# A change to a kernel

A Trainium2 kernel in Tile. Each change is traced through the code before it is run; then its result is given, and at the end why.

## The inputs

From the reference program:

~~~python
D_MODEL = 1024
BATCH = 1
SEQ = 256
DEPTH = 2
HEAD_DIM = 64
A_HEADS = 4
IDX_HEADS = 8
IDX_DIM = 64
DSA_TOPK_MAX = 256
DSA_IDX_SCALE = (IDX_HEADS ** -0.5) * (IDX_DIM ** -0.5)
B_HEADS = 4
MOBA_BLOCK = 256
MOBA_TOPK = 3
MOBA_Q_CHUNK = 64
C_HEADS = 8
Q_BLOCK = 128
D_FF = 2816
ROPE_THETA = 10000.0
RMS_EPS = 1e-6
A_WIDTH = A_HEADS * HEAD_DIM
B_WIDTH = B_HEADS * HEAD_DIM
C_WIDTH = C_HEADS * HEAD_DIM
MIX_WIDTH = A_WIDTH + B_WIDTH + C_WIDTH
IN_SIZES = (A_WIDTH, HEAD_DIM, HEAD_DIM, IDX_HEADS * IDX_DIM, IDX_DIM, IDX_HEADS,
            B_WIDTH, B_WIDTH, B_WIDTH,
            C_WIDTH, C_WIDTH, C_WIDTH, C_HEADS, C_WIDTH)
IN_WIDTH = sum(IN_SIZES)
kernel_name = "hybrid_dsa_moba_fox_macaron"
_drawn_inputs = setup_inputs
def setup_inputs(seed: int = 0) -> dict:
    key = jax.random.key(seed)
    ks = jax.random.split(key, 24)
    def w(k, shape, fan_in):
        return jax.random.normal(k, shape, jnp.float32) * (fan_in ** -0.5)
    def gain(k, shape):
        return 1.0 + 0.05 * jax.random.normal(k, shape, jnp.float32)
    return {
        "x": jax.random.normal(ks[0], (BATCH, SEQ, D_MODEL), jnp.float32),
        "ffn1_norm": gain(ks[1], (DEPTH, D_MODEL)),
        "ffn1_w_gate": w(ks[2], (DEPTH, D_MODEL, D_FF), D_MODEL),
        "ffn1_w_up": w(ks[3], (DEPTH, D_MODEL, D_FF), D_MODEL),
        "ffn1_w_down": w(ks[4], (DEPTH, D_FF, D_MODEL), D_FF),
        "mix_norm": gain(ks[5], (DEPTH, D_MODEL)),
        "w_in": w(ks[6], (DEPTH, D_MODEL, IN_WIDTH), D_MODEL),
        "forget_bias": jax.random.uniform(ks[7], (DEPTH, C_HEADS), jnp.float32, 1.0, 4.0),
        "a_q_norm": gain(ks[8], (DEPTH, HEAD_DIM)),
        "a_k_norm": gain(ks[9], (DEPTH, HEAD_DIM)),
        "b_q_norm": gain(ks[10], (DEPTH, HEAD_DIM)),
        "b_k_norm": gain(ks[11], (DEPTH, HEAD_DIM)),
        "c_q_norm": gain(ks[12], (DEPTH, HEAD_DIM)),
        "c_k_norm": gain(ks[13], (DEPTH, HEAD_DIM)),
        "w_out": w(ks[14], (DEPTH, MIX_WIDTH, D_MODEL), MIX_WIDTH),
        "ffn2_norm": gain(ks[15], (DEPTH, D_MODEL)),
        "ffn2_w_gate": w(ks[16], (DEPTH, D_MODEL, D_FF), D_MODEL),
        "ffn2_w_up": w(ks[17], (DEPTH, D_MODEL, D_FF), D_MODEL),
        "ffn2_w_down": w(ks[18], (DEPTH, D_FF, D_MODEL), D_FF),
    }
def setup_inputs(seed=0):
    import zlib
    import numpy as np
    out = dict(_drawn_inputs(seed))
    spreads = {}
    factors = {'a_q_norm': 6.051,
     'a_k_norm': 5.381,
     'b_q_norm': 6.539,
     'b_k_norm': 7.018,
     'c_q_norm': 6.051,
     'c_k_norm': 5.632}
    for name, (base, spread) in spreads.items():
        noise = np.random.default_rng([zlib.crc32(name.encode()), seed]).standard_normal(out[name].shape)
        drawn = base * np.exp(spread * noise) if base else spread * noise
        out[name] = __import__('jax').numpy.asarray(drawn.astype(out[name].dtype))
    for name, factor in factors.items():
        out[name] = (out[name] * factor).astype(out[name].dtype)
    return out
~~~

## The kernel

This version passes the check below. Parts that the changes do not touch are left out, as marked.

~~~python
import itertools
from contextlib import ExitStack
import numpy as np
import concourse.bass as bass
import concourse.tile as tile
from concourse import mybir
from concourse._compat import with_exitstack
F32 = mybir.dt.float32
F32R = mybir.dt.float32r
I32 = mybir.dt.int32
AF = mybir.ActivationFunctionType
ALU = mybir.AluOpType
AX = mybir.AxisListType
PSUM = bass.MemoryType.PSUM
P = 128
S = 256
D = 1024
KT = D // P
DFF = 2816
NF = DFF // P
DEPTH = 2
HD = 64
TOPK = 64
EPS = 1e-6
NEG = -1e30
IDX_SCALE = (8 ** -0.5) * (64 ** -0.5)
RSQRT_MAGIC = 1597463007.0 - (1 << 22) - (1 << 30)
RAW_BUFS = 5
SPLIT_BUFS = 8
HID_BUFS = 6
DOWN_LAG = 4
OUT_TAIL = 3
AC_ORDER = """
# ... lines 34 to 37 left out
HALVES_AHEAD = 2
WARM = 6
BRIDGE = 3
B_TURN, A_ROPE, B_STEP, A_ROOT, A_TURN, SUMS_STEP, MASK_STEP = 18.5, 19.1, 20, 24, 26.8, 25.3, 28.4
CHUNKS = [
# ... lines 43 to 51 left out
OUT_ORDER = [2, 3, 0, 1, 4, 5, 6, 7]
class Weights:
    def __init__(self, tc, raw_pool, split_pool):
        self.nc = tc.nc
        self.raw_pool, self.split_pool = raw_pool, split_pool
        self.raws, self.units = [], []
        self.raw_tiles, self.split_tiles, self.srcs = {}, {}, {}
        self.left = []
        self.by_hand = 0
        self.n_dma = self.n_raw_done = self.n_split = self.n_low = self.n_used = 0
    def add_raw(self, shape, parts):
        self.raws.append((shape, parts))
        self.left.append(0)
        return len(self.raws) - 1
    def add_unit(self, raw, view, n, shape):
        self.units.append((raw, view, n, shape))
        self.left[raw] += 1
    def issue(self):
        while self.n_dma < len(self.raws) and self.n_dma < self.n_raw_done + RAW_BUFS:
            shape, parts = self.raws[self.n_dma]
            n = shape[0] * shape[1]
            t = self.raw_pool.tile([P, 2048], F32, name="raw", tag="raw")
            self.raw_tiles[self.n_dma] = t[:, :n].rearrange("p (a b) -> p a b", a=shape[0])
            if self.n_dma >= self.by_hand:
                for i in range(len(parts)):
                    self.load(self.n_dma, i)
            self.n_dma += 1
    def load(self, raw, i):
        at, src = self.raws[raw][1][i]
        self.nc.sync.dma_start(self.raw_tiles[raw][at], src)
    def pump(self, count=1, low=None):
        for _ in range(count):
            if self.n_split - self.n_used >= SPLIT_BUFS - 1:
                return
            if self.n_split < len(self.units):
                self.high()
            if self.n_low < self.n_split - (self.n_split < len(self.units)):
                self.low(low)
    def high_tiles(self):
        raw, view, n, shape = self.units[self.n_split]
        src = view(self.raw_tiles[raw])
        h = self.split_pool.tile([P, 1024], F32R, name="wh", tag="wh")
        l = self.split_pool.tile([P, 1024], F32R, name="wl", tag="wl")
        hv = h[:, :n].rearrange("p (a b) -> p a b", a=shape)
        lv = l[:, :n].rearrange("p (a b) -> p a b", a=shape)
        self.split_tiles[self.n_split] = (hv, lv)
        self.srcs[self.n_split] = src
        self.n_split += 1
        return src, hv, lv
    def high(self):
        src, hv, _ = self.high_tiles()
        self.nc.scalar.copy(hv, src)
    def low(self, engine=None):
        hv, lv = self.split_tiles[self.n_low]
        (engine or self.nc.vector).tensor_tensor(lv, self.srcs[self.n_low], hv.bitcast(F32), op=ALU.subtract)
        self.low_done()
    def low_done(self):
        del self.srcs[self.n_low]
        raw = self.units[self.n_low][0]
        self.n_low += 1
        self.left[raw] -= 1
        if self.left[raw] == 0:
            self.n_raw_done += 1
            self.issue()
    def take(self):
        while self.n_low <= self.n_used:
            self.low()
        r = self.split_tiles.pop(self.n_used)
        self.n_used += 1
        return r
@with_exitstack
def kernel_body(ctx: ExitStack, tc: tile.TileContext, x, ffn1_norm, ffn1_w_gate, ffn1_w_up, ffn1_w_down,
# ... lines 124 to 126 left out
    cp = ctx.enter_context(tc.tile_pool(name="cp", bufs=1))
    raw_pool = ctx.enter_context(tc.tile_pool(name="raw", bufs=RAW_BUFS))
    split_pool = ctx.enter_context(tc.tile_pool(name="split", bufs=SPLIT_BUFS))
    xp = ctx.enter_context(tc.tile_pool(name="xp", bufs=1))
    hp = ctx.enter_context(tc.tile_pool(name="hp", bufs=HID_BUFS))
    tp = ctx.enter_context(tc.tile_pool(name="tp", bufs=9))
    sm = ctx.enter_context(tc.tile_pool(name="sm", bufs=4))
    at = ctx.enter_context(tc.tile_pool(name="at", bufs=1))
    pp = ctx.enter_context(tc.tile_pool(name="pp", bufs=4))
    dram = ctx.enter_context(tc.tile_pool(name="dram", bufs=1, space=bass.MemoryType.DRAM))
    psum = ctx.enter_context(tc.tile_pool(name="psum", bufs=4, space=PSUM))
    ctx.enter_context(tc.manual_schedule())
    V, A, G, T = nc.vector, nc.scalar, nc.gpsimd, nc.tensor
    def bank(tag):
        return psum.tile([P, 512], F32, name="ps_" + tag, tag=tag)
    def tmp(n):
        return tp.tile([P, 512], F32, name="tmp", tag="tmp")[:, :n]
    trunk = xp.tile([P, 2, D], F32, name="trunk")
    cst = cp.tile([P, 512], F32, name="cst")
    ident = cp.tile([P, P], F32, name="ident")
    rows, more_rows = tmp(P)[:16], tmp(P)[:32]
    gT = cp.tile([P, 48], F32, name="gT")
    def load_gains(to, g, eng):
        eng.dma_start(to, g.rearrange("l (k p) -> (l k) p", p=P))
    def turn_gains():
        ps = bank("gu")
        T.transpose(ps[:, :16], rows, ident[:16, :16])
        V.tensor_copy(gT[:, 0:16], ps[:, :16])
    ones = cp.tile([P, P], F32, name="ones")
    G.memset(ones, 1.0)
    minus_half = cp.tile([P, 32], F32, name="minus_half")
    G.memset(minus_half, -0.5)
    G.affine_select(out=ident, in_=ones, pattern=[[-1, P]], compare_op=ALU.is_equal, fill=0.0, base=0,
                    channel_multiplier=1)
    def load_x(mp):
        cols = slice(256 * mp, 256 * mp + 256)
        nc.sync.dma_start(trunk[:, :, cols], x[0].rearrange("(t p) d -> p t d", p=P)[:, :, cols])
    load_x(0)
    load_gains(rows, ffn1_norm, nc.scalar)
    A.activation(tmp(P), ones, AF.Exp)
    def head_gains(l):
        gb = cp.tile([P, 6, HD], F32, name="gb", tag="gb")
        for i, g in enumerate((a_q_norm, a_k_norm, b_q_norm, b_k_norm, c_q_norm, c_k_norm)):
            nc.sync.dma_start(gb[:, i], bass.AP(tensor=g.tensor, offset=g.offset + l * HD, ap=[[0, P], [1, HD]]))
        return gb
    W = Weights(tc, raw_pool, split_pool)
    def add_ffn(wg, wu, wd, first=False):
        gsrc, usrc, dsrc = (w.rearrange("(k p) c -> p k c", p=P) for w in (wg, wu, wd))
        rid = {}
        def half(kind, i):
            j = i // 2
            if (kind, j) not in rid:
                if kind == "d":
                    rid[kind, j] = W.add_raw((2, D), [(np.s_[:], dsrc[:, 2 * j:2 * j + 2, :])])
                else:
                    src = gsrc if kind == "g" else usrc
                    src = src[:, :, 256 * j:256 * j + 256]
                    cuts = [np.s_[:]]
                    if first and j < 2:
                        cuts = ([np.s_[:, 0:2], np.s_[:, 2:4], np.s_[:, 4:8]],
                                [np.s_[:, :, 0:P], np.s_[:, :, P:2 * P]])[j]
                    rid[kind, j] = W.add_raw((KT, 256), [(c, src[c]) for c in cuts])
            o = i % 2
            if kind == "d":
                W.add_unit(rid[kind, j], lambda r, o=o: r[:, o:o + 1, :], D, 1)
            elif first and j == 0:
                W.add_unit(rid[kind, j], lambda r, o=o: r[:, 4 * o:4 * o + 4], D, 4)
            else:
                W.add_unit(rid[kind, j], lambda r, o=o: r[:, :, o * P:(o + 1) * P], D, KT)
        for f in range(NF):
            half("g", f)
            half("u", f)
            if f == NF - 1:
                half("d", f - 1 - DOWN_LAG)
            if DOWN_LAG <= f != NF - 2:
                half("d", f - DOWN_LAG)
        for k in range(NF - DOWN_LAG, NF):
            half("d", k)
    def add_mixer(wi, wo):
        isrc = wi.rearrange("(k p) c -> p k c", p=P)
        osrc = wo.rearrange("(k p) c -> p k c", p=P)
        for _, cols in CHUNKS:
            n = sum(c[1] for c in cols)
            for hf in range(2):
                r = W.add_raw((4, n), [(np.s_[:, :, o:o + w], isrc[:, 4 * hf:4 * hf + 4, c:c + w])
                                       for c, w, o in cols])
                for i in range(2):
                    W.add_unit(r, lambda r, i=i: r[:, 2 * i:2 * i + 2, :], 2 * n, 2)
        for j in range(0, 8, 2):
            k0 = OUT_ORDER[j]
            r = W.add_raw((2, D), [(np.s_[:], osrc[:, k0:k0 + 2, :])])
            for i in range(2):
                W.add_unit(r, lambda r, i=i: r[:, i:i + 1, :], D, 1)
    for l in range(DEPTH):
        add_ffn(ffn1_w_gate[l], ffn1_w_up[l], ffn1_w_down[l], l == 0)
        add_mixer(w_in[l], w_out[l])
        add_ffn(ffn2_w_gate[l], ffn2_w_up[l], ffn2_w_down[l])
    W.by_hand = 4
    W.n_raw_done -= RAW_BUFS - 4
    W.issue()
    for m in range(2):
        if m:
            load_x(m)
        for i in range(2):
            W.load(i, m)
    for mp in range(2, 4):
        load_x(mp)
    for i in range(2):
        W.load(i, 2)
    load_gains(more_rows[0:16], mix_norm, nc.sync)
    load_gains(more_rows[16:32], ffn2_norm, nc.sync)
    for m in range(2):
        for i in range(2):
            W.load(2 + i, m)
    W.n_raw_done += RAW_BUFS - 4
    W.issue()
    fb = cp.tile([P, DEPTH, 8], F32, name="fb")
    def load_small():
        nc.sync.dma_start(cst, const)
        nc.sync.dma_start(fb, bass.AP(tensor=forget_bias.tensor, offset=forget_bias.offset,
                                      ap=[[0, P], [8, DEPTH], [1, 8]]))
    tri = cst[:, 0:128]
    future = cst[:, 128:256]
    cs = cst[:, 256:512].rearrange("p (t c) -> p t c", t=2)
    causal = cp.tile([P, 3 * P], F32, name="causal")
    cq = [at.tile([P, 8, HD], F32, name=f"cq{t}", tag=f"cq{t}") for t in range(2)]
    ck = [at.tile([P, 8, HD], F32, name=f"ck{t}", tag=f"ck{t}") for t in range(2)]
    va = [at.tile([P, 8, 65], F32, name=f"va{t}", tag=f"va{t}") for t in range(2)]
    vA = [at.tile([P, HD], F32, name=f"vA{t}", tag=f"vA{t}") for t in range(2)]
    vB = [at.tile([P, 4, HD], F32, name=f"vB{t}", tag=f"vB{t}") for t in range(2)]
    for t in range(2):
        G.memset(va[t][:, :, 64:65], 1.0)
    def mm(o, l, r, start, stop):
        T.matmul(o, l, r, start=start, stop=stop, skip_group_check=True)
    def mm3(o, lhs, rhs, start, stop):
        mm(o, lhs[0], rhs[0], start, False)
        mm(o, lhs[0], rhs[1], False, False)
        mm(o, lhs[1], rhs[0], False, stop)
    def rsqrt(dst, src, per, n, tag):
        y = sm.tile([P, 32], F32, name="y_" + tag, tag="y_" + tag, bufs=1)[:, :n]
        V.tensor_scalar(dst, src, per, EPS, op0=ALU.mult, op1=ALU.add)
        G.tensor_tensor(y, dst, minus_half[:, :n], op=ALU.pow)
        return y
    class Norm:
        def __init__(self, which, l):
            self.col = 16 * which + 8 * l
            self.x = xp.tile([P, KT, 2, S], F32R, name="xhl", tag="xhl")
            self.h, self.l = self.x[:, :, 0], self.x[:, :, 1]
            self.ss = sm.tile([P, 4], F32, name="ss4", tag="ss4")
        def high(self, m, src):
            A.activation(self.h[:, m], src, AF.Copy, scale=gT[:, self.col + m:self.col + m + 1])
        def low(self, m, src):
            V.scalar_tensor_tensor(self.l[:, m], src, gT[:, self.col + m:self.col + m + 1],
                                   self.h[:, m].bitcast(F32), op0=ALU.mult, op1=ALU.subtract)
        def turn(self, mp):
            ps = bank("acc").rearrange("p (m s) -> p m s", m=2)
            for t in range(2):
                for i in range(2):
                    T.transpose(ps[:, i, t * P:(t + 1) * P], trunk[:, t, (2 * mp + i) * P:(2 * mp + i + 1) * P], ident)
            return ps
        def half(self, c):
            ps = [self.turn(2 * c + i) for i in range(2)]
            srcs = [(4 * c + i, ps[i // 2][:, i % 2]) for i in range(4)]
            for m, src in srcs:
                self.high(m, src)
            for m, src in srcs:
                self.low(m, src)
            for t in range(2):
                self.squares(t, c)
        def squares(self, t, c):
            A.activation(tmp(512), trunk[:, t, 512 * c:512 * c + 512], AF.Square,
                         accum_out=self.ss[:, 2 * c + t:2 * c + t + 1])
        def sums(self):
            a = sm.tile([P, 2], F32, name="msq", tag="msq")
            V.tensor_tensor(a, self.ss[:, 0:2], self.ss[:, 2:4], op=ALU.add)
            self.r = rsqrt(a, a, 1.0 / D, 2, "n")
        def broadcast(self, more=False):
            ps = bank("acc")
            for t in range(2):
                T.transpose(ps[:, t * P:(t + 1) * P], self.r[:, t:t + 1].to_broadcast([P, P]), ident)
            if more:
                T.transpose(ps[:, S:S + 32], more_rows, ident[:32, :32])
            self.rb = xp.tile([P, S], F32, name="rb", tag="rb")
            A.copy(self.rb, ps[:, :S])
            if more:
                A.copy(gT[:, 16:48], ps[:, S:S + 32])
    def tokens(o, q, hid, w, start, stop, cols=slice(0, 512)):
        t, c = q % 2, q // 2
        mm3(o, [h[:, t * P:(t + 1) * P] for h in hid], [v[:, 0, 512 * c + cols.start:512 * c + cols.stop] for v in w],
            start, stop)
    def residual(q, ps, factor, cols=slice(0, 512)):
        t, c = q % 2, q // 2
        d = trunk[:, t, 512 * c + cols.start:512 * c + cols.stop]
        V.scalar_tensor_tensor(d, ps, factor, d, op0=ALU.mult, op1=ALU.add)
        return d
    def ffn(norm, nxt, aside=None, first=False):
        hid = {}
        def down(k):
            w = W.take()
            for q in range(4):
                tokens(acc[q], q, hid[k], w, k == 0, False)
            del hid[k]
        def finish(ks):
            ws = [(k, W.take()) for k in ks]
            dst = out[0].rearrange("(t p) d -> p t d", p=P)
            for q in range(4):
                for c in ((0, 512),) if q < 3 else ((0, 256), (256, 512)):
                    c = slice(*c)
                    o = bank("gu")[:, :S] if c.start else acc[q][:, c]
                    if c.start:
                        residual(q, acc[q][:, c], 0.25, c)
                    for k, w in ws:
                        tokens(o, q, hid[k], w, c.start > 0 and k == ks[0], k == ks[-1], c)
                    d = residual(q, o, 0.25, c)
                    at = 512 * (q // 2) + c.start
                    nc.sync.dma_start(dst[:, q % 2, at:at + c.stop - c.start], d)
        class Pair:
            def __init__(self, ws=None):
                self.ws = ws or [[[v[:, k] for k in range(KT)] for v in W.take()] for _ in range(2)]
                self.ps = [bank("gu").rearrange("p (a b) -> p a b", a=2) for _ in range(2)]
            def wide(self, ks):
                for w, ps in zip(self.ws, self.ps):
                    for k in ks:
                        mm(ps, w[0][k], norm.x[:, k], k == 0, False)
            def narrow(self, ks):
                for w, ps in zip(self.ws, self.ps):
                    for k in ks:
                        mm(ps[:, 0], w[1][k], norm.h[:, k], False, k == KT - 1)
            def swapped(self, between):
                for w, ps in zip(self.ws, self.ps):
                    for k in range(KT):
                        mm(ps[:, 0], w[1][k], norm.h[:, k], k == 0, False)
                between()
                for w, ps in zip(self.ws, self.ps):
                    for k in range(KT):
                        mm(ps, w[0][k], norm.x[:, k], False, k == KT - 1)
                return self.ps
            def both(self, ks=range(KT)):
                self.wide(ks)
                self.narrow(ks)
                return self.ps
        def summed(ps):
            o = tmp(S)
            A.copy(o, ps[:, 1])
            V.tensor_tensor(o, ps[:, 0], o, op=ALU.add)
            return o
        def gated(t_):
            V.tensor_tensor(t_, t_, norm.rb, op=ALU.mult)
            th = tmp(S)
            A.activation(th, t_, AF.Tanh, scale=0.5)
            return t_, th
        def hidden(f, t_, th, u, pumps=1):
            late = f >= NF - 2
            V.tensor_tensor(t_, u, t_, op=ALU.mult)
            hh = hp.tile([P, S], F32R, name="hh", tag="hh")
            hl = hp.tile([P, S], F32R, name="hl", tag="hl")
            (V.tensor_copy if late else A.copy)(hh, t_)
            if not late:
                W.pump(pumps)
            V.tensor_tensor(hl, t_, hh.bitcast(F32), op=ALU.subtract)
            if late:
                W.pump(pumps)
            hid[f] = (hh, hl)
        def silu(t_, th):
            V.scalar_tensor_tensor(t_, th, 1.0, t_, op0=ALU.add, op1=ALU.mult)
            V.tensor_tensor(t_, t_, norm.rb, op=ALU.mult)
        def opening():
            low = [W.high_tiles() for _ in range(2)]
            p0, p1 = (Pair([[[v[:, k, f * P:(f + 1) * P] for k in range(4)] for v in (h, l)] for _, h, l in low])
                      for f in range(2))
            def split(i, m, high, E):
                src, h, l = low[i]
                ks = slice(2 * m, 2 * m + 2)
                high(h[:, ks], src[:, ks])
                E.tensor_tensor(l[:, ks], src[:, ks], h[:, ks].bitcast(F32), op=ALU.subtract)
            def wide(i, k):
                for p in (p0, p1):
                    mm(p.ps[i], p.ws[i][0][k], norm.x[:, k], k == 0, False)
            def narrow(i, k):
                for p in (p0, p1):
                    mm(p.ps[i][:, 0], p.ws[i][1][k], norm.h[:, k], False, False)
            def turn(mp):
                ps = []
                for m in (2 * mp, 2 * mp + 1):
                    ps.append(bank("acc")[:, :S])
                    for t in range(2):
                        T.transpose(ps[-1][:, t * P:(t + 1) * P], trunk[:, t, m * P:(m + 1) * P], ident)
                return ps
            def parts(mp, ps):
                for i in range(2):
                    norm.high(2 * mp + i, ps[i])
                for i in range(2):
                    norm.low(2 * mp + i, ps[i])
            def squares(c):
                for t in range(2):
                    norm.squares(t, c)
            xT = turn(0)
            warm_up(BRIDGE)
            for m in range(2):
                ks = (2 * m, 2 * m + 1)
                parts(m, xT)
                split(0, m, G.tensor_copy, V)
                split(1, m, A.copy, G)
                for k in ks:
                    wide(0, k)
                if m:
                    xT = turn(2)
                for k in ks:
                    narrow(0, k)
                if m:
                    squares(0)
                    parts(2, xT)
                xT = turn(2 * m + 1)
                for k in ks:
                    wide(1, k)
                for k in ks:
                    narrow(1, k)
            parts(3, xT)
            for _ in range(2):
                W.low_done()
                W.take()
            src, h, _ = W.high_tiles()
            G.tensor_copy(h, src)
            W.high()
            W.low()
            W.low()
            squares(1)
            high = [W.take() for _ in range(2)]
            for f, p in enumerate((p0, p1)):
                for w, u in zip(p.ws, high):
                    for part, v in zip(w, u):
                        part.extend(v[:, k, f * P:(f + 1) * P] for k in range(4))
            return p0, p1
        lo, hi = range(KT // 2), range(KT // 2, KT)
        if first:
            p0, p1 = opening()
        else:
            p0, p1 = Pair(), Pair()
            p0.wide(lo)
            norm.half(1)
            p0.narrow(lo)
            p1.both(lo)
        W.pump()
        norm.sums()
        (g0, u0), (g1, u1) = p0.both(hi), p1.ps
        W.pump()
        g0, u0 = summed(g0), summed(u0)
        W.pump()
        p1.wide(hi)
        norm.broadcast(first)
        p1.narrow(hi)
        W.pump()
        t_, th = gated(g0)
        if not first:
            W.pump()
        silu(t_, th)
        hidden(0, t_, th, u0, int(not first))
        acc = [bank("acc") for _ in range(4)]
        for f in range(1, NF):
            last = f == NF - 1
            def lagging():
                if DOWN_LAG <= f != NF - 2:
                    down(f - DOWN_LAG - last)
            if f == 1:
                g, u = g1, u1
            elif f % 2:
                g, u = Pair().swapped(lagging)
            else:
                p = Pair()
                p.wide(range(KT))
                lagging()
                p.narrow(range(KT))
                g, u = p.ps
            if last:
                W.pump()
            low_first = first and f == 1
            g = summed(g)
            if low_first:
                W.low()
            if not last:
                u = summed(u)
            t_, th = gated(g)
            if last:
                W.low()
                down(f - DOWN_LAG)
            else:
                if low_first:
                    W.high()
                else:
                    W.pump()
                if f == 1:
                    lagging()
                if f >= DOWN_LAG:
                    W.pump()
            silu(t_, th)
            hidden(f, t_, th, summed(u) if last else u, 3 if last else 1 + (first and f in (2, 3)))
            if f == 4 and first:
                load_small()
            if f == 8 and aside:
                aside()
        ks = list(range(NF - DOWN_LAG, NF))
        return tail(acc, hid, ks, 0.25, nxt) if nxt else finish(ks)
    def tail(acc, rhs, ks, factor, make_norm, late=None):
        nxt = make_norm()
        ws = dict(zip(ks, [W.take() for _ in ks]))
        def part(q, some):
            for k in some:
                tokens(acc[q], q, rhs[k], ws[k], False, k == ks[-1])
        ahead = [0] * 4
        if late:
            part(0, ks[:2])
            part(1, ks[:1])
            late()
            part(1, ks[1:2])
            part(2, ks[:1])
            ahead = [2, 2, 1, 0]
        for q in range(4):
            part(q, ks[ahead[q]:])
            residual(q, acc[q], factor)
            if q == 2:
                nxt.half(0)
        W.pump()
        return nxt
    tab = at.tile([P, 4, 2, 2, HD], F32, name="tab")
    gc = at.tile([P, HD], F32, name="gc")
    gq = at.tile([P, HD], F32, name="gq")
    def mixer_tables(l):
        gb = head_gains(l)
        for i in range(4):
            g = gb[:, i]
            if i % 2 == 0:
                G.tensor_tensor(gq, g, eighth, op=ALU.mult)
                g = gq
            gs = g[:, None, :].to_broadcast([P, 2, HD])
            G.tensor_tensor(tab[:, i, 0], cs[:, :, 0:64], gs, op=ALU.mult)
            G.tensor_tensor(tab[:, i, 1, :, 0:32], cs[:, :, 64:96], gs[:, :, 32:64], op=ALU.mult)
            G.tensor_tensor(tab[:, i, 1, :, 32:64], cs[:, :, 96:128], gs[:, :, 0:32], op=ALU.mult)
        G.tensor_tensor(gc, gb[:, 4], gb[:, 5], op=ALU.mult)
        G.tensor_tensor(gc, gc, eighth, op=ALU.mult)
    eighth = cp.tile([P, HD], F32, name="eighth")
    G.memset(eighth, HD ** -0.5)
    def mixer(l, norm, nxt):
        side, count = [], itertools.count()
        step = [0]
        def at_step(n, fn):
            side.append((n, next(count), fn))
        def run_side():
            due = sorted(x for x in side if x[0] <= step[0])
            for x in due:
                x[2]()
            side[:] = [x for x in side if x[0] > step[0]]
        def heads(ap, n):
            return ap.rearrange("p (h d) -> p h d", h=n)
        def rope(x, ta, tb, E=G):
            n = x.shape[1]
            bc = lambda a: a[:, None, :].to_broadcast([P, n, a.shape[1]])
            b = tp.tile([P, S], F32, name="swapped", tag="swapped", bufs=2)
            b = heads(b[:, :n * HD], n)
            G.tensor_tensor(b[:, :, 0:32], x[:, :, 32:64], bc(tb[:, 0:32]), op=ALU.mult)
            G.tensor_tensor(b[:, :, 32:64], x[:, :, 0:32], bc(tb[:, 32:64]), op=ALU.mult)
            E.tensor_tensor(x, x, bc(ta), op=ALU.mult)
            E.tensor_tensor(x, x, b, op=ALU.add)
        def scale_heads(dst, x, rs):
            n = dst.shape[1]
            wide = x.to_broadcast([P, n, HD]) if x.shape[1] < n else x
            G.tensor_tensor(dst, wide, rs[:, :, None].to_broadcast([P, n, HD]), op=ALU.mult)
        def squares(ps, t, n):
            sq = tmp(64 * n)
            A.activation(sq, ps, AF.Square, scale=norm.r[:, t:t + 1])
            return heads(sq, n)
        def square_sums(ss, sq):
            V.tensor_reduce(ss, sq, axis=AX.X, op=ALU.add)
        def head_rs(ss, n, tag):
            return rsqrt(ss, ss, 1.0 / HD, n, tag)
        def minus(rs, n, tag):
            m = sm.tile([P, 32], F32, name="minus_" + tag, tag="minus_" + tag, bufs=1)[:, :n]
            G.tensor_scalar(m, rs, -1.0, None, op0=ALU.mult)
            return m
        def evac(dst, ps, t, scale=None):
            A.activation(dst, ps, AF.Copy, scale=norm.r[:, t:t + 1])
        def pairs_T(dst, xs):
            n = dst.shape[1]
            for j in range(0, n, 2):
                m = min(2, n - j)
                ps = bank("acc")
                for i in range(m):
                    for t in range(2):
                        T.transpose(ps[:, i * S + t * P:i * S + (t + 1) * P],
                                    xs[t][:, (j + i) * P:(j + i + 1) * P], ident)
                A.copy(dst[:, j:j + m], ps[:, :m * S].rearrange("p (h s) -> p h s", h=m))
        def products(bs, cols, q, k, start):
            for e, b in enumerate(bs):
                rows_ = slice(HD * e, HD * (e + 1))
                mm(b[:, cols], q[rows_], k[rows_], start, True)
        st = {}
        def post_iq(ps):
            rot = [[hp.tile([P, S], F32, name="iqr", tag="hl") for _ in range(2)] for t in range(2)]
            for t in range(2):
                for jj in range(2):
                    evac(rot[t][jj], ps[t][:, jj * S:(jj + 1) * S], t)
                    rope(heads(rot[t][jj], 4), cs[:, t, 0:64], cs[:, t, 64:128], V)
            def turn_iq(jj):
                if jj == 0:
                    st["iqT"] = at.tile([P, 4, S], F32, name="iqT", tag="kT")
                pairs_T(st["iqT"][:, 2 * jj:2 * jj + 2], [rot[t][jj] for t in range(2)])
            for jj in range(2):
                at_step(8 + jj, lambda jj=jj: turn_iq(jj))
        def post_ib(ps):
            ss = sm.tile([P, 2, 4], F32, name="ssbq", tag="ss")
            st["iw"] = at.tile([P, 2, 8], F32, name="iw", tag="iw")
            lf = at.tile([P, 2, 8], F32, name="lf", tag="lf")
            la = at.tile([P, 2, 8], F32, name="la", tag="la")
            small = [at.tile([P, 80], F32, name=f"ix{t}", tag=f"ix{t}") for t in range(2)]
            rot = [hp.tile([P, S], F32, name="bqr", tag="hl") for _ in range(2)]
            ikd = [at.tile([P, 2, HD], F32, name=f"ikd{t}", tag=f"kd{t}") for t in range(2)]
# ... lines 642 to 644 left out
            for t in range(2):
                x = small[t][:, None, 0:64]
                rope(x, cs[:, t, 0:64], cs[:, t, 64:128], V)
                V.tensor_copy(ikd[t], x.to_broadcast([P, 2, HD]))
                V.tensor_tensor(lf[:, t], small[t][:, 72:80], fb[:, l], op=ALU.add)
                V.tensor_scalar(st["iw"][:, t], small[t][:, 64:72], IDX_SCALE, None, op0=ALU.mult)
# ... lines 651 to 655 left out
            def bq_norm():
                for t in range(2):
                    square_sums(ss[:, t], sq[t])
                st["rb"] = minus(head_rs(ss.rearrange("p t h -> p (t h)"), 8, "bq"), 8, "b")
            at_step(10.6, bq_norm)
            def bq_turn():
                st["bqT"] = at.tile([P, 2, S], F32, name="bqT", tag="qs")
                pairs_T(st["bqT"], rot)
            at_step(B_TURN, bq_turn)
            def log_sigmoid():
                A.activation(la, lf, AF.Abs)
                A.activation(la, la, AF.Exp, scale=-1.0)
                A.activation(la, la, AF.Ln, bias=1.0)
                A.activation(small[0][:, 0:1], ones[:, 0:1], AF.Exp)
# ... lines 670 to 672 left out
            st["ikT"] = at.tile([P, 1, S], F32, name="ikT", tag="ikT")
            at_step(10.2, lambda: pairs_T(st["ikT"], [d.rearrange("p a b -> p (a b)") for d in ikd]))
            def index(t):
                n = P * (t + 1)
                per = 4 // (t + 1)
                bs = [[bank("acc") for _ in range(2)] for _ in range(t + 1)]
                for j in range(4):
                    i = j % per
                    products(bs[j // per], slice(i * n, (i + 1) * n), st["iqT"][:, j, t * P:(t + 1) * P],
                             st["ikT"][:, 0, :n], i == 0)
                sc = st["score"][t]
# ... lines 684 to 692 left out
            def index_begin():
                st["score"] = [at.tile([P, P * (t + 1)], F32, name=f"score{t}", tag=f"score{t}") for t in range(2)]
                st["cmask"] = [causal[:, 0:P], causal[:, P:]]
# ... lines 696 to 698 left out
            def topk():
                m8 = [sm.tile([P, 8], F32, name="m8", tag="m8") for t in range(2)]
                for t in range(2):
                    V.max(out=m8[t], in_=st["score"][t])
                for t in range(2):
                    V.match_replace(out=st["score"][t], in_to_replace=m8[t], in_values=st["score"][t],
                                    imm_value=-3e38)
            def amask():
                am = at.tile([P, 3 * P], F32, name="amask", tag="amask")
                V.tensor_scalar(am[:, P:2 * P], st["score"][1][:, 0:P], -2e38, None, op0=ALU.is_gt)
                for t in range(2):
                    V.scalar_tensor_tensor(am[:, 2 * t * P:(2 * t + 1) * P], st["score"][t][:, t * P:(t + 1) * P],
                                           -2e38, future, op0=ALU.is_gt, op1=ALU.max)
                V.tensor_scalar(am, am, NEG, None, op0=ALU.mult)
                st["amask"] = am
# ... lines 714 to 716 left out
            def cumsum():
                b = bank("acc")
                mm(b[:, 0:16], tri, lf.rearrange("p t h -> p (t h)"), True, False)
                mm(b[:, 8:16], ones, lf[:, 0], False, True)
                st["nf"] = at.tile([P, 16], F32, name="nf", tag="nf")
                A.activation(st["nf"], b[:, 0:16], AF.Copy, scale=-1.0)
            def forget_rows():
                b = bank("acc")
                for t in range(2):
                    T.transpose(b[:8, t * P:(t + 1) * P], st["nf"][:, 8 * t:8 * t + 8], ident)
                fT = at.tile([8, 3 * P], F32, name="fT", tag="fT")
                A.copy(fT[:, 0:P], b[:8, 0:P])
                A.copy(fT[:, P:3 * P], b[:8, :S])
                st["fd"] = dram.tile([8, 3 * P], F32, name="fd", tag="fd")
                A.dma_start(st["fd"], fT)
            def mask_tiles():
                m = at.tile([P, 4, 3 * P], F32, name="fmask", tag="kT")
                g = at.tile([P, 2, 3 * P], F32, name="gmask", tag="gmask")
                st["fmask"] = [m[:, 0:2], m[:, 2:4], g]
                spread(m, 0)
                spread(g, 4)
# ... lines 738 to 740 left out
        def spread(m, h):
            rows_ = st["fd"][h:h + m.shape[1]]
            A.dma_start(m, bass.AP(tensor=rows_.tensor, offset=rows_.offset, ap=[[0, P]] + list(rows_.ap)))
        def add_causal(j):
            m = st["fmask"][j].rearrange("p h (b c) -> p h b c", b=3)[:, :, 0:3:2]
            both = causal.rearrange("p (b c) -> p b c", b=3)[:, None, 0:3:2].to_broadcast([P, 2, 2, P])
            G.tensor_tensor(m, m, both, op=ALU.add)
        def post_a(ps):
            ss = sm.tile([P, 2, 5], F32, name="ssa", tag="ss")
            rot = [hp.tile([P, S], F32, name="aqr", tag="hl") for _ in range(2)]
            ak = [at.tile([P, 1, HD], F32, name=f"ak{t}", tag=f"ak{t}") for t in range(2)]
            akd = [at.tile([P, 2, HD], F32, name=f"akd{t}", tag=f"kd{t}") for t in range(2)]
# ... lines 753 to 758 left out
            def a_rope(t):
                rope(heads(rot[t], 4), tab[:, 0, 0, t], tab[:, 0, 1, t])
                rope(ak[t], tab[:, 1, 0, t], tab[:, 1, 1, t])
            for t in range(2):
                at_step(A_ROPE + t, lambda t=t: a_rope(t))
            def a_norm():
                for t in range(2):
                    square_sums(ss[:, t], sq[t])
                rs = head_rs(ss.rearrange("p t h -> p (t h)"), 10, "a")
                for t in range(2):
                    scale_heads(akd[t], ak[t], rs[:, 5 * t + 4:5 * t + 5])
                st["ra"] = minus(rs, 10, "a")
            at_step(A_ROOT, a_norm)
            def a_turn():
                st["aqT"] = at.tile([P, 2, S], F32, name="aqT", tag="qs")
                st["akT"] = at.tile([P, 1, S], F32, name="akT", tag="ikT")
                pairs_T(st["aqT"], rot)
                pairs_T(st["akT"], [d.rearrange("p a b -> p (a b)") for d in akd])
            at_step(A_TURN, a_turn)
        def post_b(ps):
            ss = sm.tile([P, 2, 4], F32, name="ssbk", tag="ss")
            rot = [hp.tile([P, S], F32, name="bkr", tag="hl") for _ in range(2)]
# ... lines 781 to 786 left out
            def bk_norm():
                for t in range(2):
                    square_sums(ss[:, t], sq[t])
                rs = head_rs(ss.rearrange("p t h -> p (t h)"), 8, "bk")
                for t in range(2):
                    x = heads(rot[t], 4)
                    scale_heads(x, x, rs[:, 4 * t:4 * t + 4])
            def bk_turn():
                st["bkT"] = at.tile([P, 2, S], F32, name="bkT", tag="kT")
                pairs_T(st["bkT"], rot)
            at_step(14.8, bk_norm)
            at_step(B_TURN, bk_turn)
            def qk_b(kind, h):
                return st["bqT"][:, h // 2], st["bkT"][:, h // 2]
            run_heads([("B", h) for h in range(4)], qk_b, "acc", lambda i, fn: at_step(B_STEP + i, fn))
        c_ss = at.tile([P, 2, 2, 8], F32, name="c_ss", tag="c_ss")
        def c_sums(i, dst, ps, when):
            sq = []
            for t in range(2):
                evac(dst[t], heads(ps[t], 8), t)
                sq.append(squares(ps[t], t, 8))
            def sums():
                for t in range(2):
                    square_sums(c_ss[:, i, t], sq[t])
            at_step(when, sums)
        def post_ck(ps):
            c_sums(0, ck, ps, 21)
        def post_cq(ps):
            c_sums(1, cq, ps, 25)
            for t in range(2):
                q = cq[t]
                G.tensor_tensor(q, q, gc[:, None, :].to_broadcast([P, 8, HD]), op=ALU.mult)
            def c_norm():
                rs = head_rs(c_ss.rearrange("p i t h -> p (i t h)"), 32, "c")
                for t in range(2):
                    for i, d in enumerate((ck, cq)):
                        x = d[t]
                        scale_heads(x, x, rs[:, 16 * i + 8 * t:16 * i + 8 * t + 8])
            at_step(25.7, c_norm)
        def post_cv(ps):
            for t in range(2):
                evac(va[t][:, :, 0:64], heads(ps[t], 8), t)
        hr = sm.tile([P, 2], F32, name="hr", tag="hr")
        at_step(22.3, lambda: V.tensor_scalar(hr, norm.r, 0.5, None, op0=ALU.mult))
        def post_cg(ps):
            spare = xp.tile([P, 4096], F32, name="spare", tag="xhl")
            st["cT"] = spare[:, :2048].rearrange("p (h c s) -> p h c s", h=4, c=2)
            sg = spare[:, 2048:3072].rearrange("p (t d) -> p t d", t=2)
            st["fmask"].append(spare[:, 3072:3840].rearrange("p (h c) -> p h c", h=2))
            for t in range(2):
                A.activation(sg[:, t], ps[t], AF.Tanh, scale=hr[:, t:t + 1])
            spread(st["fmask"][3], 6)
            for t in range(2):
                G.tensor_scalar(sg[:, t], sg[:, t], 0.5, 0.5, op0=ALU.mult, op1=ALU.add)
            st["add"] = add_causal
            st["sg"] = sg
        def run_heads(hs, qk, tag, emit=None):
            pj, pt, op, sums, bs = {}, {}, {}, {}, {}
            def by_feature(i):
                return hs[i][0] != "C"
            def scores(i):
                kind, h = hs[i]
                if h % 2:
                    return
                q, k = qk(kind, h)
                bs[i], bs[i + 1] = bank(tag), bank(tag)
                for cols, qs, ks in ((slice(0, P), slice(0, P), slice(0, P)),
                                     (slice(P, 3 * P), slice(P, S), slice(0, S))):
                    products((bs[i], bs[i + 1]), cols, q[:, qs], k[:, ks], cols.start == 0)
            def masks(i):
# ... lines 857 to 860 left out
                nm = sm.tile([P, 2], F32, name="nm", tag="nm")
                for t, c in enumerate((slice(0, P), slice(P, 3 * P))):
                    scale = -1.0
                    if kind != "C":
# ... lines 865 to 869 left out
            def exps(i):
                s, nm = pj[i]
                p = pp.tile([P, 3 * P], F32, name="p", tag="p")
                if by_feature(i):
                    sums[i] = sm.tile([P, 2], F32, name="sums", tag="ri")
                for t, c in enumerate((slice(0, P), slice(P, 3 * P))):
                    total = {"accum_out": sums[i][:, t:t + 1]} if i in sums else {}
                    A.activation(p[:, c], s[:, c], AF.Exp, bias=nm[:, t:t + 1], scale=-1.0, **total)
                pj[i] = p
            def divide(i):
                p, r = pj[i], sums.pop(i)
                V.reciprocal(r, r)
                for t, c in enumerate((slice(0, P), slice(P, 3 * P))):
                    V.tensor_scalar(p[:, c], p[:, c], r[:, t:t + 1], None, op0=ALU.mult)
            def flip(i, copy=A.copy):
                b = bank(tag)
                for j in range(3):
                    T.transpose(b[:, j * P:(j + 1) * P], pj[i][:, j * P:(j + 1) * P], ident)
                d = pp.tile([P, 3 * P], F32, name="pT", tag="pT")
                copy(d, b[:, :3 * P])
                pt[i] = d
                del pj[i]
            def values(i):
                kind, h = hs[i]
                e = i % 2
                if by_feature(i):
                    if e == 0:
                        return
                    b = op[i // 2] = bank(tag)[:, :S]
                    ds = [pt.pop(i - 1), pt.pop(i)]
                    for t in range(2):
                        qs = slice(t * P, S)
                        for j, d in enumerate(ds):
                            v = vA[t] if kind == "A" else vB[t][:, h - 1 + j]
                            mm(b[HD * j:HD * (j + 1), qs], v, d[:, 2 * t * P:2 * P + t * P], t == 0, t == 1)
                    return
                d = pt.pop(i)
                b = bank(tag)[:, :130].rearrange("p (t c) -> p t c", t=2)
                v = [va[t][:, h] for t in range(2)]
                mm(b[:, 0], d[:, 0:P], v[0], True, True)
                mm(b[:, 1], d[:, P:2 * P], v[0], False, False)
                mm(b[:, 1], d[:, 2 * P:3 * P], v[1], False, True)
                ri = sm.tile([P, 2], F32, name="ri", tag="ri")
                V.reciprocal(ri, b[:, :, 64])
                if e == 0:
                    op[i // 2] = pp.tile([P, 2, P], F32, name="o", tag="o", bufs=2)
                o = op[i // 2][:, :, e * HD:(e + 1) * HD]
                for t in range(2):
                    V.scalar_tensor_tensor(o[:, t], b[:, t, 0:64], ri[:, t:t + 1],
                                           st["sg"][:, t, h * HD:(h + 1) * HD], op0=ALU.mult, op1=ALU.mult)
            def outT(i):
                kind, h = hs[2 * i]
                k = dict(A=0, B=2, C=4)[kind] + h // 2
                b = o = op.pop(i)
                if not by_feature(2 * i):
                    b = bank(tag)
                    for t in range(2):
                        T.transpose(b[:, t * P:(t + 1) * P], o[:, t], ident)
                if k < 6:
                    hh = hp.tile([P, S], F32R, name="oh", tag="hh")
                    hl = hp.tile([P, S], F32R, name="ol", tag="hl")
                else:
                    both = tp.tile([P, 512], F32R, name="ohl", tag="tmp")
# ... lines 933 to 935 left out
                def low():
                    V.tensor_tensor(hl, b[:, :S], hh.bitcast(F32), op=ALU.subtract)
# ... lines 938 to 947 left out
        for name, cols in CHUNKS:
            n = sum(c[1] for c in cols)
            ps = [bank("gu") for _ in range(2)]
            for u in range(4):
                w = W.take()
                for kk in range(2):
                    k = 2 * u + kk
                    for t in range(2):
                        ts = slice(t * P, (t + 1) * P)
                        mm3(ps[t][:, :n], (norm.h[:, k, ts], norm.l[:, k, ts]), [v[:, kk] for v in w],
                            k == 0, k == KT - 1)
                    if name == "iq" and k == 0:
                        norm.half(1)
                if name == "iq" and u == 1:
                    norm.sums()
                step[0] += 1
                run_side()
                W.pump(2 if name == "iq" else 1)
            posts[name](ps)
        while side:
            step[0] += 1
            run_side()
        acc = [bank("acc") for _ in range(4)]
        def out_halves():
            todo = [(j, 0) for j in range(HALVES_AHEAD)] + [(j, 1) for j in range(HALVES_AHEAD)]
            todo += [(j, hf) for j in range(HALVES_AHEAD, 8 - OUT_TAIL) for hf in range(2)]
            w = {}
            for j, hf in todo:
                if hf == 0:
                    w[j] = W.take()
                for q in (2 * hf, 2 * hf + 1):
                    tokens(acc[q], q, oT[OUT_ORDER[j]], w[j], j == 0, False)
                yield
        halves = out_halves()
        cT = st["cT"]
        def c_T(j, copy, b=None):
            b = bank("gu") if b is None else b
            for c, src in enumerate((cq, ck)):
                for t in range(2):
                    T.transpose(b[:, c * S + t * P:c * S + (t + 1) * P], src[t][:, 2 * j:2 * j + 2], ident)
            copy(cT[:, j], b.rearrange("p (c s) -> p c s", c=2))
        def qk_ac(kind, h):
            if kind == "A":
                return st["aqT"][:, h // 2], st["akT"][:, 0]
            return cT[:, h // 2, 0], cT[:, h // 2, 1]
        hs = [("A", h) for h in range(4)] + [("C", h) for h in range(8)]
        scores, masks, exps, divide, flip, values, outT = run_heads(hs, qk_ac, "gu")
        run = dict(h=lambda i: next(halves), w=lambda i: W.pump(), m=masks, e=exps, d=divide,
                   s=lambda i: scores(2 * i), f=flip, F=lambda i: flip(i, V.tensor_copy),
                   c=lambda i: c_T(i, A.copy, acc[2 + i % 2]), C=lambda i: c_T(i, V.tensor_copy, acc[2 + i % 2]),
# ... lines 998 to 1003 left out
    def before_mixer(l):
        if l == 0:
            V.memset(causal[:, P:2 * P], 0.0)
            for t in range(2):
                V.tensor_scalar(causal[:, 2 * t * P:(2 * t + 1) * P], future, NEG, None, op0=ALU.mult)
        mixer_tables(l)
    warm = bank("gu")
    def warm_up(n, begin=False):
        for i in range(n):
            mm(warm[:, :P], ones, ones, begin and i == 0, i == n - 1)
    warm_up(WARM, True)
    norm = Norm(0, 0)
    turn_gains()
    for l in range(DEPTH):
        norm = ffn(norm, lambda: Norm(1, l), lambda: before_mixer(l), l == 0)
        norm = mixer(l, norm, lambda: Norm(2, l))
        norm = ffn(norm, (lambda: Norm(0, l + 1)) if l + 1 < DEPTH else None)
_INS = ["x", "ffn1_norm", "ffn1_w_gate", "ffn1_w_up", "ffn1_w_down", "mix_norm", "w_in", "forget_bias",
        "a_q_norm", "a_k_norm", "b_q_norm", "b_k_norm", "c_q_norm", "c_k_norm", "w_out",
        "ffn2_norm", "ffn2_w_gate", "ffn2_w_up", "ffn2_w_down"]
def _constants(np):
    inv = (1.0 / np.power(10000.0, np.arange(0, HD, 2, dtype=np.float64) / HD)).astype(np.float32)
    ang = np.arange(S, dtype=np.float32)[:, None] * inv[None, :]
    c, s = np.cos(ang), np.sin(ang)
    rot = np.concatenate([c, c, -s, s], axis=1).astype(np.float32).reshape(2, P, P)
    i = np.arange(P)
    return np.ascontiguousarray(np.concatenate(
        [i[:, None] <= i[None, :], i[None, :] > i[:, None], rot[0], rot[1]], axis=1), dtype=np.float32)
def kernel(**inputs):
# ... lines 1033 to 1037 left out
    for name in _INS + ["const"]:
        a = _constants(np) if name == "const" else np.ascontiguousarray(inputs[name])
        arrays[f"in_{name}_dram"] = a
        args.append(nc.dram_tensor(f"in_{name}_dram", a.shape, mybir.dt.from_np(a.dtype),
                                   kind="ExternalInput").ap())
    args.append(nc.dram_tensor("out_0_dram", (1, S, D), F32, kind="ExternalOutput").ap())
# ... lines 1044 to 1048 left out
~~~

## The check

Each version is built for the chip and then run in the instruction-level simulator with its race detector on. The run must end, and the outputs must be finite and agree with the reference within bounds. A version can fail by a data race, a semaphore race, a deadlock, NaN or inf, wrong values, a read of memory that it has not written, or a refusal by the build. The simulator fills memory that was never written with NaN and refuses most reads of bytes that still belong to an earlier tile. Tile gives a tile its slot at its first write; tiles of one tag take their slots in the order in which the code first writes them, while other ready work may be reordered; a deadlock over slots is found when the kernel is built.

## Change 1, to the kernel above

~~~diff
--- before.py
+++ after.py
@@ -257,7 +257,8 @@
     for t in range(2):
         G.memset(va[t][:, :, 64:65], 1.0)
     def mm(o, l, r, start, stop):
-        T.matmul(o, l, r, start=start, stop=stop, skip_group_check=True)
+        return T.matmul(o, l, r, start=start, stop=stop, skip_group_check=True)
+    behind = mybir.DependencyInfo(mybir.DependencyClass.Sync, mybir.DependencyReason.DATA)
     def mm3(o, lhs, rhs, start, stop):
         mm(o, lhs[0], rhs[0], start, False)
         mm(o, lhs[0], rhs[1], False, False)
@@ -360,6 +361,23 @@
                 for w, ps in zip(self.ws, self.ps):
                     for k in range(KT):
                         mm(ps, w[0][k], norm.x[:, k], False, k == KT - 1)
+                return self.ps
+            def by_rows(self, between):
+                for turn in range(2):
+                    for part in range(2):
+                        for k in range(KT):
+                            for e in range(2):
+                                i = e ^ turn
+                                rows_ = slice(HD * e, HD * (e + 1))
+                                o, r = ((self.ps[i], norm.x[rows_, k]), (self.ps[i][:, 0], norm.h[rows_, k]))[part]
+                                first_, last_ = k + part == 0, part and k == KT - 1
+                                ins = mm(o, self.ws[i][part][k][rows_], r, first_ and not turn, bool(last_ and turn)).ins
+                                if first_ and turn and e == 0:
+                                    tc.add_manual_dep(ins, passed.name, behind, reason="row halves")
+                    if turn == 0:
+                        passed = G.nop(nofuse=True).ins
+                        tc.add_manual_dep(passed, ins.name, behind, reason="row halves")
+                        between()
                 return self.ps
             def both(self, ks=range(KT)):
                 self.wide(ks)
@@ -489,6 +507,8 @@
                     down(f - DOWN_LAG - last)
             if f == 1:
                 g, u = g1, u1
+            elif DOWN_LAG <= f != NF - 2:
+                g, u = Pair().by_rows(lagging)
             elif f % 2:
                 g, u = Pair().swapped(lagging)
             else:
~~~

### Trace

1. Hunks in order.
   - `mm` now returns the matmul handle, and `behind` is a new Sync/DATA dependency record. No buffers are touched.
   - The new method `Pair.by_rows(between)` touches the two "gu" banks `self.ps[0..1]`, the split tiles in `self.ws`, `norm.x` and `norm.h`. It adds one `G.nop` and two manual edges per call.
   - The f loop in `ffn` gets a branch `elif DOWN_LAG <= f != NF - 2` that runs `Pair().by_rows(lagging)` ahead of the odd/even branches.

2. Which trips change? NF = 2816/128 = 22 and DOWN_LAG = 4.
   - f = 1 keeps `g1, u1`. f = 2 stays wide/narrow and f = 3 stays `swapped`.
   - f = 4..19 and f = 21 take `by_rows`. f = 20 equals NF-2, so it falls to the even branch with an empty `lagging`.
   - The guard in `lagging` is the same expression, so `between()` always performs one `down`: `down(0)` at f = 4, `down(5)` at f = 9, and `down(21-4-1) = down(16)` at f = 21, followed later by the existing `down(17)`.
   - The take order is two from `Pair()` and then one from `down`, as in both older branches. The unit order in `add_ffn` is still matched.

3. Shapes and names.
   - `self.ws[i][part][k]` is `v[:, k]`, shape [128,128]. `[rows_]` gives [64,128] at partition 0 or 64.
   - `norm.x[rows_, k]` is [64,2,256], 512 columns. `norm.h[rows_, k]` is [64,256]. `self.ps[i]` is [128,2,256] F32, exactly 2 KiB or one bank.
   - Contraction rows agree at 64 on both operands, both start in the same row half, and both are F32R. `products` already issues 64-row operands at partitions 0 and 64, in F32. The Trainium skill puts row tiles at starts 0/32/64/96, and nothing in it limits them to one dtype.
   - `last_` is 0 or a bool and is wrapped in `bool`. `first_ and not turn` is a bool.
   - `passed` is bound at the end of turn 0, before its use in turn 1. `ins` there is the last matmul of turn 0.

4. Do the sums come out whole? Bank 0 (gate) first.
   - Turn 0, part 0, k = 0, e = 0: i = 0, rows 0-63, start True over all 512 columns. k = 1..7 add. Part 1, k = 0..7 adds low weights times `norm.h` into columns 0-255.
   - Turn 1 has i = e ^ 1, so bank 0 receives e = 1, rows 64-127, with start False throughout. Stop is set at part 1, k = 7.
   - Bank 1 gets rows 64-127 in turn 0, where its own first matmul (e = 1, k = 0) starts, and rows 0-63 in turn 1.
   - Each bank therefore has one start covering the whole bank on 128 partitions, then 31 additions: 16 per turn. All 128 contraction rows appear once for each of high×(h,l) and low×h, the same products as `both`. Only the fp32 summation order moves, which `swapped` already varies.

5. Do two row tiles meet in one bank within a turn? Neighbours e = 0 and e = 1 go to `ps[i]` and `ps[1-i]`, separate `bank("gu")` tiles. In turn 0 the 64-row streams hit bank 0 and bank 1. In turn 1 they are exchanged. No bank is shared inside a turn.

6. Across the turns, the real danger is that bank 1 moves from row tile 64 to row tile 0, and bank 0 the other way. Queue order alone does not separate different row tiles, and Tile adds no semaphore between two TensorE instructions that write one tile.
   - The code does add one: `tc.add_manual_dep(passed, ins.name, ...)` makes the Pool nop wait on the last turn-0 matmul (part 1, k = 7, e = 1, bank 1). `tc.add_manual_dep(ins, passed.name, ...)` makes the first turn-1 matmul (part 0, k = 0, e = 0, bank 1) wait on the nop.
   - A nop's increment is weak as a completion signal for earlier work on its own engine. Here it follows its own wait on the matmul's completion semaphore, so it relays that completion.
   - `nofuse=True` asks that the nop be kept separate.

7. Does the relay also cover bank 0? The last turn-0 write to bank 0 is k = 7, e = 0, issued just before the awaited matmul.
   - The Trainium skill's TensorE page states that matmuls start and complete in program order, measured with row-packed tiles too. The awaited completion therefore implies the bank 0 write is done.
   - In turn 1 the first bank 0 write (e = 1, k = 0) has no edge of its own, because of `e == 0`. It stands behind the waiting e = 0 matmul in the same queue, and only weight loads are pulled ahead. F32R matmuls load their own weights.
   - This needs the issue order as written. The body is under `tc.manual_schedule()`; its exact guarantee is not printed, but the name and the shape of the kernel point that way.

8. Edge direction: could the arguments be reversed? In both calls the later instruction is first and the earlier one's name is second. `issue_after` is described as adding an edge to `ins` from each later instruction, which matches.

9. Can the PE→Pool→PE loop close into a deadlock?
   - The nop waits on an already issued matmul. The `down` matmuls in `between()` follow turn 0 on PE and do not need the nop. Turn 1 waits on a nop written earlier.
   - Pool work ahead of the nop, for instance the table products from `before_mixer` at f = 8 ahead of f = 9's nop, waits on `gb` and `cst` DMAs issued earlier. Every wait points back in program order.

10. Slots. `by_rows` still reads gate and up, high and low, after `down`.
   - Of the split tiles, `between()` writes at most an `lv`, through `take` when `n_low <= n_used`. That tile reuses the slot of an older unit, not of the current pair, whose units are `n_used-1` and `n_used-2` when `down` calls `take`.
   - New `wh` writes come from `W.pump` after the pair. `hh`/`hl` of trip f are still written after `down(f-4)`.
   - "gu" still takes two of four slots per pair.

11. Readers: `summed` reads `ps[:, 1]` on ScalarE and `ps[:, 0]` on VectorE.
   - Each bank's last writer is in turn 1, from one row tile, and the reader waits for it. Turn-0 writes are older and already ordered by step 6.
   - The next PE work is full-row or in other banks, and reuse of a "gu" slot waits for its readers. The `acc` banks used in `between()` are distinct from "gu".

12. Weighing: the partly omitted `run_heads`, `masks` and post functions are not touched and carry no weight here. The riskiest new access is turn 1's write to bank 0 from the upper row tile. It is closed by the nop edge on the last turn-0 matmul together with in-order matmul completion and queue order. Remaining doubt lies in the builder's treatment of the Sync manual edge and the nop. Forecast: passes.

Verdict before the run: it passes the check (chance of passing: 72 in 100).

### Result

The version passed the check. It also gave the right result on a Trainium2 chip.

## Why change 1 passed

A near version failed with a data race:

~~~text
PsumBankConflict: PSUM bank conflict (core 0): PE WRITE(ps_gu_501) and the earlier PE WRITE(ps_gu_501) both use PSUM bank 3, partitions 0-31, and nothing orders them: the earlier instruction is PE instruction #189 and engine PE is only synchronized with PE instructions through #125. PSUM collision: two Tensor Engine matmuls from different row tiles (stationary operands at SBUF partitions 64 and 0, tiling mode 64x128) write the same PSUM bank quadrant (partitions 0-127 and 0-127) without ordering. The PE array runs different row tiles of one tiling mode concurrently; on trn2 this is NRT error 1004 (PSUM_COLLISION) at 4 or more fp32 columns per matmul and silently wrong sums at 1-2 columns.
[cut]
~~~

From that version to this one:

~~~diff
--- before.py
+++ after.py
@@ -258,6 +258,6 @@
         G.memset(va[t][:, :, 64:65], 1.0)
     def mm(o, l, r, start, stop):
-        return T.matmul(o, l, r, start=start, stop=stop, skip_group_check=True).ins
-    done = mybir.DependencyInfo(mybir.DependencyClass.Sync, mybir.DependencyReason.DATA)
+        return T.matmul(o, l, r, start=start, stop=stop, skip_group_check=True)
+    behind = mybir.DependencyInfo(mybir.DependencyClass.Sync, mybir.DependencyReason.DATA)
     def mm3(o, lhs, rhs, start, stop):
         mm(o, lhs[0], rhs[0], start, False)
@@ -364,5 +364,4 @@
                 return self.ps
             def by_rows(self, between):
-                last = {}
                 for turn in range(2):
                     for part in range(2):
@@ -373,9 +372,10 @@
                                 o, r = ((self.ps[i], norm.x[rows_, k]), (self.ps[i][:, 0], norm.h[rows_, k]))[part]
                                 first_, last_ = k + part == 0, part and k == KT - 1
-                                ins = mm(o, self.ws[i][part][k][rows_], r, first_ and not turn, bool(last_ and turn))
-                                if turn and first_:
-                                    tc.add_manual_dep(ins, last[i].name, done, reason="bank")
-                                last[i] = ins
+                                ins = mm(o, self.ws[i][part][k][rows_], r, first_ and not turn, bool(last_ and turn)).ins
+                                if first_ and turn and e == 0:
+                                    tc.add_manual_dep(ins, passed.name, behind, reason="row halves")
                     if turn == 0:
+                        passed = G.nop(nofuse=True).ins
+                        tc.add_manual_dep(passed, ins.name, behind, reason="row halves")
                         between()
                 return self.ps
~~~

The weak spot is the change of turn. With `i = e ^ turn`, bank `ps[1]` passes from row tile 64 to row tile 0, and `ps[0]` the other way, while different row tiles of one tiling mode can run at once and may not share a bank quadrant. The PE queue does not separate them.

What separates them is the detour through Pool. `passed = G.nop(nofuse=True).ins` depends on the last matmul of turn 0, and the first matmul of turn 1 depends on `passed.name`. The Trainium skill says matmuls complete in program order, so that one completion also covers `ps[0]`. The later matmul on `ps[0]` stands behind the waiting one in the queue.

The near version had an edge for each bank, `tc.add_manual_dep(ins, last[i].name, done, reason="bank")`, also of class Sync, but from PE to PE. The message reports PE "only synchronized with PE instructions through #125" when the earlier write was #189, with stationary operands at 64 and 0. So the direct edge gave no wait covering that write. The deciding rule, that two row tiles of one tiling mode on one bank quadrant need a synchronised order, stands both in the message and in the skill's PSUM page.

The trace in hindsight. Step 6 decided it: it saw that queue order does not protect the exchange of row tiles and that the Pool nop relays a completion. Step 7 closed the other bank from the stated in-order completion of matmuls. Recounted: trips 4 to 19 and 21, one start plus 31 additions per bank, 16 matmuls per bank per turn, `down(16)` then `down(17)` at trip 21. Step 7 rested partly on a guess about `tc.manual_schedule()`. The doubt of step 12 about the Sync edge and the nop is settled for this route: the checker accepted it, and the chip gave the right result.

To carry over. When row-tiled matmuls of one tiling mode hand one PSUM bank quadrant from one row tile to another, check that a wait on completion (here through another engine) or an explicit drain stands between them on the PE; in this case a manual Sync edge between two PE instructions did not provide such a wait.
